# A change to a kernel

A Trainium2 kernel in raw Bass for eight cores. Each change is traced through the code before it is run; then its result is given, and at the end why.

## The inputs

From the reference program:

~~~python
D_MODEL = 2048
BATCH = 8
SEQ = 2048
DEPTH = 1
CHUNK = 64
SUB_CHUNK = 16
N_SUB = CHUNK // SUB_CHUNK
A_HEADS = 8
A_HEAD_DIM = 128
A_WIDTH = A_HEADS * A_HEAD_DIM
B_HEADS = 4
B_KEY_DIM = 128
B_VAL_DIM = 256
B_KEY_WIDTH = B_HEADS * B_KEY_DIM
B_VAL_WIDTH = B_HEADS * B_VAL_DIM
GK_RANK = 16
GATE_LOGIT_NORMALIZER = 16.0
IN_WIDTH = 4 * A_WIDTH + 2 * B_KEY_WIDTH + 2 * B_VAL_WIDTH + GK_RANK + 2 * D_MODEL
FFN_HIDDEN = -(-(8 * D_MODEL) // (3 * 256)) * 256
N_MOD = 6
EPS = 1e-6
kernel_name = "hgrn2_gla_parallel_hybrid_adaln"
def setup_inputs(seed: int = 0) -> dict:
    key = jax.random.key(seed)
    ks = jax.random.split(key, 20)
    D, L = D_MODEL, DEPTH
    def nrm(k, shape, s):
        return jax.random.normal(k, shape, jnp.float32) * s
    return {
        "x": nrm(ks[0], (BATCH, SEQ, D), 1.0),
        "c": nrm(ks[1], (BATCH, D), 1.0),
        "w_ada": nrm(ks[2], (L, D, N_MOD * D), 0.5 * D ** -0.5),
        "b_ada": nrm(ks[3], (L, N_MOD * D), 0.01),
        "norm1_w": 1.0 + nrm(ks[4], (L, D), 0.02),
        "w_in": nrm(ks[5], (L, D, IN_WIDTH), D ** -0.5),
        "w_gk2": nrm(ks[6], (L, GK_RANK, B_KEY_WIDTH), GK_RANK ** -0.5),
        "b_gk2": nrm(ks[7], (L, B_KEY_WIDTH), 0.01),
        "lb_param": nrm(ks[8], (L + 1, A_WIDTH), 0.5),
        "a_norm_w": 1.0 + nrm(ks[9], (L, A_HEAD_DIM), 0.02),
        "b_norm_w": 1.0 + nrm(ks[10], (L, B_VAL_DIM), 0.02),
        "w_up_a": nrm(ks[11], (L, A_WIDTH, D), A_WIDTH ** -0.5),
        "w_up_b": nrm(ks[12], (L, B_VAL_WIDTH, D), B_VAL_WIDTH ** -0.5),
        "w_o": nrm(ks[13], (L, D, D), D ** -0.5),
        "norm2_w": 1.0 + nrm(ks[14], (L, D), 0.02),
        "w_ffn_in": nrm(ks[15], (L, D, 2 * FFN_HIDDEN), D ** -0.5),
        "w_ffn_out": nrm(ks[16], (L, FFN_HIDDEN, D), FFN_HIDDEN ** -0.5),
        "final_norm_w": 1.0 + nrm(ks[17], (D,), 0.02),
    }
~~~

## The kernel

This version passes the check below. Parts that the changes do not touch are left out, as marked.

~~~python
import numpy as np
import concourse.bass as bass
import concourse.mybir as mybir
from concourse.bass_utils import run_bass_kernel_spmd
from contextlib import ExitStack
F32 = mybir.dt.float32
BF16 = mybir.dt.bfloat16
AF = mybir.ActivationFunctionType
ALU = mybir.AluOpType
D = 2048
T = 2048
ST = 1024
NST = T // ST
EPS = 1e-6
KB = 1024
NSLOT = 10
SM_BADA = 0
SM_N1 = 96
SM_N2 = 112
SM_NF = 128
SM_LB0 = 144
SM_LB1 = 152
SM_ANW = 160
SM_BNW = 161
SM_BGK = 163
SM_CT = 167
NSM = 183
HEADS = [('B', 0), ('A', 0), ('A', 1), ('B', 1), ('A', 2), ('A', 3), ('B', 2), ('A', 4), ('A', 5), ('B', 3), ('A', 6), ('A', 7)]
NSTEP = {'A': 8, 'B': 12, 'C': 8}
TAIL = {
    'A': [['T1'], ['A0', 'KV0'], ['A1'], ['O00', 'KV1'], ['N0'], ['O10'], ['N1'], []],
    'B': [['A0', 'KV0'], ['A1'], ['O00'], ['O01', 'KV1'], ['N0'], ['O10'], ['O11'], ['N1']],
# ... lines 33 to 40 stand in the diff
        mine = steps.setdefault(at, [])
        for _ in range(parts):
            if n % 4 == 0 and n > 0:
                mine.append(('turn', blk + n // 4 - 1))
            mine.append(('part', blk + n // 4, n % 4))
# ... lines 46 to 57 stand in the diff
class Count:
    def __init__(self, h, name):
        self.h = h
        self.name = name
        self.n = 0
        self.marks = {}
    def up(self, key=None, by=1):
        self.n += by
        if key is not None:
            self.marks[key] = self.n
        return by
    def at(self, key):
        return self.marks.get(key, 1) if Count.counting else self.marks[key]
    counting = False
class Uses:
    def __init__(self):
        self.n = 0
        self.at = {}
class NoIns:
    def then_inc(self, sem, by=1):
        return self
class NoEngine:
    def wait_ge(self, sem, value):
        return None
    def matmul(self, *a, **k):
        return NoIns()
    def transpose(self, *a, **k):
        return NoIns()
    def activation(self, *a, **k):
        return NoIns()
    def tensor_tensor(self, *a, **k):
        return NoIns()
    def tensor_scalar(self, *a, **k):
        return NoIns()
    def scalar_tensor_tensor(self, *a, **k):
        return NoIns()
    def tensor_copy(self, *a, **k):
        return NoIns()
# ... lines 96 to 101 left out
def build_nc():
# ... lines 103 to 120 left out
    with es:
        R1b = es.enter_context(nc.sbuf_tensor("R1", [128, 64 * KB // 4], F32))
        R23b = es.enter_context(nc.sbuf_tensor("R23", [128, 94 * KB // 4], F32))
        WRb = es.enter_context(nc.sbuf_tensor("WR", [128, NSLOT * 4 * KB // 4], F32))
        CSb = es.enter_context(nc.sbuf_tensor("CS", [128, 21 * KB // 4], F32))
        PBb = es.enter_context(nc.psum_tensor("PB", [128, 4096], F32))
        def mem(base, off, n, dt, parts=128):
            size = n * (2 if dt == BF16 else 4)
            ap = base[0:parts, off // 4:(off + size) // 4]
# ... lines 130 to 212 left out
        class SevenLong:
            def __init__(self, kh, keeps):
# ... lines 215 to 219 left out
                def place(n, k):
                    at = n * kh + k
                    return mem(WRb, FEW * 4096 + at * 1024, 512, BF16) if at < 16 else r23(56 * KB + (at - 16) * 1024, 512, BF16)
# ... lines 223 to 228 left out
                def temp(n):
                    return lambda k, m: (mem(WRb, FEW * 4096 + (n * kh + k) * 1024, m * 512, BF16) if n * kh + k < 16
# ... lines 231 to 296 left out
        product7 = sem("part_product_done")
# ... lines 298 to 300 left out
        every = [product7, act_seven, dve_seven, dve_sum, *full_pd, *free_pd, *full.values(), *free.values(), pe_sq, pe_ada, act_small, act_sq, act_norm, act_h,
                 act_front, act_tail, dve_small, dve_mod, dve_x, dve_h, dve_front, dve_state, dve_y, dve_mg, dve_res, dve_out]
        wsem = [es.enter_context(nc.semaphore(f"weights_landed_{i}")) for i in range(NSLOT)]
# ... lines 304 to 309 left out
        class Ring(Uses):
            def clear(self):
                self.size = NSLOT
                self.next = 0
                self.turn = [0] * NSLOT
                self.user = [None] * NSLOT
            def take(self, key):
                i = self.next if self.next < self.size else 0
                self.next = (i + 1) % self.size
# ... lines 319 to 321 left out
        ring = Ring()
# ... lines 323 to 366 left out
        def slot_ap(key, n, dt=BF16):
            return mem(WRb, ring.at.get(key, (0, 1))[0] * 4096, n, dt)
        def wait_loaded(e, key):
            i, turn = ring.at.get(key, (0, 1))
# ... lines 371 to 379 left out
        def pe_half(e, key, wkey, chunks, hf, each=None, width=128):
# ... lines 381 to 392 left out
        def pe_seven(e, key, prev, w1, w2, X, read_c, t1):
# ... lines 394 to 399 left out
            def part(name, out, lhs, rhs, first):
# ... lines 401 to 403 left out
                ins.then_inc(product7.h, product7.up((key, name)))
# ... lines 405 to 432 left out
            part('P4', C, a22, X.T['T4'], False)
# ... lines 434 to 447 left out
        def pe_squares(e, src, acc, key, first, last, halves=(0, 1)):
            for hf in halves:
                ins = e.matmul(bank(acc + hf), ones, H(src, hf), start=first, stop=last)
# ... lines 451 to 593 left out
        def pe_heads(e, s):
# ... lines 595 to 602 left out
            for i, (kind, h) in enumerate(HEADS):
                for slot in range(NSTEP[kind]):
# ... lines 605 to 610 left out
                    if s == 0 and (i, slot) in ADA_AT:
                        pe_ada_pd(e, blk)
                    elif s == 0 and (i, slot - 1) in ADA_AT:
                        pe_turn_pd(e, blk)
                        blk += 1
        def pe_merge(e, s):
# ... lines 617 to 631 left out
            for fc in range(2, 16):
# ... lines 633 to 635 left out
                if s == 0:
                    pe_ada_steps(e, ADA_MERGE[fc])
            back(15)
            if s == 0:
                pe_ada_steps(e, ADA_MERGE[16])
# ... lines 641 to 683 left out
        def weights_of(key):
            name = {'o7': 'o', 'fo7': 'fo'}[key[0]]
            return (name, *key[1:]), (name, *key[1:-1], key[-1] + 1)
        def pe_seven_add(e, X, key, two_ago, first):
# ... lines 688 to 690 left out
            def part(name, out, lhs, rhs, begins):
# ... lines 692 to 694 left out
                ins.then_inc(product7.h, product7.up((key, name)))
# ... lines 696 to 719 left out
            part('P4', B, w2[:, half:2 * half], X.T['T4'], False)
# ... lines 721 to 723 left out
        def pe_out(e, s):
# ... lines 725 to 741 left out
            pairs_left([('o7', s, fc) for fc in OUT7])
            for hf in range(2):
                for fc in range(OUT_LAST, 16):
# ... lines 745 to 759 left out
        def pe_ffn(e, s, before):
# ... lines 761 to 768 left out
            pull = iter(range(17)) if s + 1 < NST else iter(())
# ... lines 770 to 782 left out
            for q in range(4):
# ... lines 784 to 792 left out
                if plain_quarter(s, q):
# ... lines 794 to 805 left out
        def plain_quarter(s, q):
            return q == 3 and s + 1 < NST
# ... lines 808 to 824 left out
                    pe_squares(e, sqG[(fc - 1) % 2], B_T, ('g', s, fc - 1), fc == 1, False)
        def pe_fo_two(e, s, q):
            rows = actT[0:GROUP[q]]
            for hf in range(2):
                pe_half(e, ('fo', s, q, 0, hf), ('fo', s, q, 0), rows, hf, each=pe_hidden(e, s, q, hf))
            u = [pd_use(('fo', s, q, 1, hf)) for hf in range(2)]
            wait_pair_free(e, u[0])
            wait_loaded(e, ('fo', s, q, 1))
            w = slot_ap(('fo', s, q, 1), 2048)
            p = pair_of(u[0])
            for hf in (1, 0):
                for kc, row in enumerate(rows):
                    ins = e.matmul(bank(u[hf] % 4), w[:, kc * 128:(kc + 1) * 128], H(row, hf), start=kc == 0, stop=kc == len(rows) - 1)
                ins.then_inc(full_pd[p].h, full_pd[p].up(('fo', s, q, 1, hf)))
        def pe_fo_pair(e, s, q, n, extra):
            key = ('fo7', s, q, 2 + 2 * n)
            out_set[key] = out_banks(n, extra)
            if n == 1:
                wait_pd_read(e)
            pe_seven_add(e, seven_l[q], key, ('fo7', s, q, 2 * n - 2) if n > 1 else None, n == 0)
        def pairs_left(keys):
            first = (pd.n % 4) // 2
            odd = keys[-1] if len(keys) % 2 == 0 else keys[-2]
            left[first] = [(dve_seven, (odd, 'x12b'))]
            left[1 - first] = [(dve_seven, (odd, 'x21')), (dve_seven, (keys[-1], 'x21'))]
        def pe_fo(e, s, q):
            pe_fo_two(e, s, q)
            e.wait_ge(act_norm.h, act_norm.at(('rsD', s, 1)))
            for n in range(7):
                pe_fo_pair(e, s, q, n, (4, 5))
            pairs_left([('fo7', s, q, 2 + 2 * n) for n in range(7)])
        def pe_fo_squares(e, s, before):
            for fc, hf in before:
                key = ('g', s, fc, 1 if hf is None else hf)
                e.wait_ge(act_sq.h, act_sq.at(key))
                pe_squares(e, sqG[fc % 2], B_T, key, fc == 0, fc == 15, halves=(0, 1) if hf is None else (hf,))
        def pe_fo_last(e, s):
# ... lines 862 to 874 stand in the diff
            pe_fo_squares(e, s, before)
        def tensor_program(e):
            e.wait_ge(dve_small.h, dve_small.at('ones'))
            e.wait_ge(act_small.h, act_small.at('cond'))
            def turn(n):
                blk = OPEN[n]
                bank_use(B_O, ('turn', blk))
                wait_bank_free(e, B_O)
                wait_bank_read(e, B_S, ('ada', blk))
                pe_ada_turn(e, blk, bank(B_O), full[B_O], ('turn', blk))
            def add_chunks(g):
                for name in EARLY:
                    for hf in range(2):
                        key = (name, 0, 0, hf)
                        if g == 0:
                            e.wait_ge(csem[name], 16)
                            if name == 'k':
                                spare_use(B_T + hf, key)
                                e.wait_ge(act_norm.h, act_norm.at(('rsA',)))
                            else:
                                wait_pair_free(e, pd_use(key))
                        for c in range(4 * g, 4 * g + 4):
                            if name == EARLY[0] and hf == 0:
                                if c % 2 == 0:
                                    e.wait_ge(act_h.h, act_h.at(('h', 0, c)))
                                else:
                                    e.wait_ge(dve_h.h, dve_h.at(('h', 0, c)))
                            ins = e.matmul(pd_ap(key), early[name][:, c * 128:(c + 1) * 128], H(hT[c], hf), start=c == 0, stop=c == 15)
                        if g == 3:
                            done = full[B_T + hf] if name == 'k' else full_pd[pair_of(pd.at[key])]
                            ins.then_inc(done.h, done.up(key))
            for n, blk in enumerate(OPEN):
                bank_use(B_S, ('ada', blk))
                wait_bank_free(e, B_S)
                for kq in range(4):
                    pe_ada_part(e, blk, kq, B_S * 512, full[B_S], ('ada', blk))
                    if kq == 0 and n > 0:
# ... lines 912 to 1043 left out
        def act_heads(e, s):
            blk = 8
            for i, (kind, h) in enumerate(HEADS):
                for slot in range(NSTEP[kind]):
# ... lines 1048 to 1053 left out
                    if s == 0 and (i, slot) in ADA_AT:
# ... lines 1055 to 1061 left out
        def act_merge(e, s):
# ... lines 1063 to 1073 left out
            def gates7(fc):
# ... lines 1075 to 1080 left out
                e.wait_ge(product7.h, product7.at((key, 'P2')))
# ... lines 1082 to 1096 left out
            for fc in range(2, 16):
                if s == 0:
                    act_ada_steps(e, ADA_MERGE[fc])
                gates7(fc)
            if s == 0:
                act_ada_steps(e, ADA_MERGE[16])
        def act_p1(e, key, dst):
            e.wait_ge(product7.h, product7.at((key, 'P1')))
            e.activation(out=dst, in_=seven_bank(key, 0), func=AF.Copy).then_inc(act_seven.h, act_seven.up((key, 'p1')))
        def act_out(e, s):
            def square(fc):
                if fc >= 2:
                    e.wait_ge(pe_sq.h, pe_sq.at(('o', s, fc - 2, 1)))
                out_written(e, s, fc, 1)
                e.activation(out=sqD[fc % 2], in_=xres[fc], func=AF.Square).then_inc(act_sq.h, act_sq.up(('o', s, fc, 1)))
            for n, fc in enumerate(OUT7):
# ... lines 1113 to 1115 left out
                if n == 0:
                    square(0)
                e.wait_ge(product7.h, product7.at((key, 'P1')))
                e.activation(out=B, in_=A, func=AF.Copy).then_inc(act_seven.h, act_seven.up((key, 'seed')))
                square(fc - 2 if n > 0 else 1)
                if n > 0:
                    square(fc - 1)
            square(OUT_LAST - 2)
            square(OUT_LAST - 1)
            for hf in range(2):
                for fc in range(OUT_LAST, 16):
                    two = (fc - 2, 1) if hf == 0 and fc < OUT_LAST + 2 else (fc - 2, hf) if fc >= OUT_LAST + 2 else (14 + fc % 2, 0)
                    e.wait_ge(pe_sq.h, pe_sq.at(('o', s, *two)))
                    wait_evicted(e, ('o', s, fc, hf))
                    e.activation(out=H(sqD[fc % 2], hf), in_=H(xres[fc], hf), func=AF.Square).then_inc(act_sq.h, act_sq.up(('o', s, fc, hf)))
                    if hf == 1:
                        act_norm2(e, s, 0, NORM2[fc - OUT_LAST])
        def out_written(e, s, fc, hf):
            if 2 <= fc < OUT_LAST:
# ... lines 1135 to 1150 left out
        def act_ffn(e, s):
# ... lines 1152 to 1168 left out
            def gate7(jj):
# ... lines 1170 to 1175 left out
                e.wait_ge(product7.h, product7.at((key, 'P2')))
# ... lines 1177 to 1181 left out
            one = iter(range(17)) if s + 1 < NST else iter(())
            two = iter(range(17, 33)) if s + 1 < NST else iter(())
# ... lines 1184 to 1197 left out
            for q in range(4):
                for j in range(3 if q == 0 else 0, GROUP[q]):
                    if q == 0 and s == 0:
                        act_ada_steps(e, ADA_FFN.get(j, ()))
                    gate7(G0[q] + j)
                    if takes_input(q, j):
                        ahead(one)
                if plain_quarter(s, q):
                    for fc in range(16):
                        ahead(two)
                        if fc >= 2:
                            e.wait_ge(pe_sq.h, pe_sq.at(('g', s, fc - 2)))
                        wait_evicted(e, ('fo', s, 3, fc, 1))
                        e.activation(out=sqG[fc % 2], in_=xres[fc], func=AF.Square).then_inc(act_sq.h, act_sq.up(('g', s, fc)))
                elif q < 3:
                    for n in range(7):
                        act_fo_seed(e, s, q, n)
                else:
                    act_fo_last(e, s)
            if s + 1 < NST:
                act_gk_low(e, s + 1)
                e.wait_ge(pe_sq.h, pe_sq.at(('g', s, 15)))
                act_rsqrt(e, rsG, pq, D, ('rsG', s))
        def wait_seed(e, n, plain, pairs):
            if n < 2:
                wait_evicted(e, (*plain, n, 1))
            else:
                e.wait_ge(dve_seven.h, dve_seven.at(((pairs, *plain[1:], 2 * n - 2 if n > 2 else 4), 'x21')))
        def act_fo_seed(e, s, q, n):
            key = ('fo7', s, q, 2 + 2 * n)
            A, _, B = (bank(b) for b in out_set.get(key, (0, 0, 0)))
            wait_seed(e, n, ('fo', s, q), 'fo7')
            e.wait_ge(product7.h, product7.at((key, 'P1')))
            e.activation(out=B, in_=A, func=AF.Copy).then_inc(act_seven.h, act_seven.up((key, 'seed')))
        def act_fo_last(e, s):
            def square(fc):
                if fc >= 2:
# ... lines 1235 to 1262 stand in the diff
                wait_evicted(e, ('fo', s, 3, fc, 1 if fc < 2 else hf))
        def scalar_program(e):
            e.wait_ge(csem['smalls'], 16)
            e.wait_ge(dve_small.h, dve_small.at('ones'))
            e.activation(out=condw.rearrange("p (k w) -> p k w", w=32)[:, :, 0:1], in_=sm(SM_CT, 16).rearrange("p (k o) -> p k o", o=1),
                         func=AF.Silu).then_inc(act_small.h, act_small.up('cond'))
            e.wait_ge(dve_small.h, dve_small.at('lbt'))
            e.activation(out=lb, in_=lbt, func=AF.Sigmoid).then_inc(act_small.h, act_small.up('lb'))
            e.wait_ge(act_small.h, act_small.n)
            e.activation(out=omlb, in_=lb, func=AF.Identity, bias=1.0, scale=-1.0).then_inc(act_small.h, act_small.up())
            e.wait_ge(act_small.h, act_small.n)
            e.activation(out=fsc, in_=omlb, func=AF.Identity, scale=0.5).then_inc(act_small.h, act_small.up('fsc'))
            e.activation(out=nanw, in_=sm(SM_ANW), func=AF.Identity, scale=-1.0).then_inc(act_small.h, act_small.up('nanw'))
            e.activation(out=nbgk, in_=sm(SM_BGK, 4), func=AF.Identity, scale=-1.0).then_inc(act_small.h, act_small.up('nbgk'))
            e.wait_ge(act_small.h, act_small.n)
            def row(n):
                blk = OPEN[n]
                e.wait_ge(full[B_S].h, full[B_S].at(('ada', blk)))
                e.activation(out=row_of(blk), in_=bank(B_S), func=AF.Copy).then_inc(free[B_S].h, free[B_S].up())
            for n in range(2):
                for c in range(8 * n, 8 * n + 8):
                    if c >= 2:
                        e.wait_ge(pe_sq.h, pe_sq.at(('a', c - 2)))
                    e.wait_ge(x0sem[c // 2], 16)
                    e.activation(out=sqA0[c % 2], in_=xall[c], func=AF.Square).then_inc(act_sq.h, act_sq.up(('a', c)))
                row(n)
            e.wait_ge(pe_sq.h, pe_sq.at(('a', 15)))
            act_rsqrt(e, rsA, pq, D, ('rsA',))
            for g in range(4):
                e.wait_ge(dve_mod.h, dve_mod.at(('a1', g)))
                for c in range(4 * g, 4 * g + 4, 2):
                    e.wait_ge(dve_x.h, dve_x.at(('a', c)))
                    e.activation(out=hT[c], in_=xall[c], func=AF.Identity, bias=col(mod, c), scale=col(a1, c)).then_inc(
                        act_h.h, act_h.up(('h', 0, c)))
                if g < 3:
                    row(2 * g + 2)
                    row(2 * g + 3)
# ... lines 1300 to 1313 left out
        def dve_front_part(e, s, i, slot):
# ... lines 1315 to 1337 left out
            else:
                if slot == 3:
# ... lines 1340 to 1342 left out
                    for f in range(2):
                        dve_self(e, dve_front)
                        v4 = H(F2, f).rearrange("p (b two t) -> p b two t", two=2, t=64)
# ... lines 1346 to 1378 left out
        def dve_step(e, s, i, step):
# ... lines 1380 to 1385 left out
            elif step[:2] == 'KV':
# ... lines 1387 to 1389 left out
                dve_self(e, dve_state)
                e.tensor_copy(out=state(0), in_=pers_of(i) if hf == 0 else state(nch)).then_inc(dve_state.h, dve_state.up())
                e.wait_ge(full[B_O].h, full[B_O].at((step, s, i)))
                e.wait_ge(dve_front.h, dve_front.at(('ebl', s, i, 1)))
                hh = nch // 2
                last = {}
                for ci in range(nch):
                    last[kv_place(C, nch * hf + ci, ci)[0]] = ci
                for ci in range(nch):
                    c = nch * hf + ci
                    bk, sl = kv_place(C, c, ci)[:2]
                    dve_self(e, dve_state)
                    ins = e.scalar_tensor_tensor(out=state(ci + 1), in0=state(ci), scalar=col(S.ebl, c), in1=bank(bk)[:, sl * dv:(sl + 1) * dv],
                                                 op0=ALU.mult, op1=ALU.add)
                    if last[bk] == ci:
                        ins.then_inc(free[bk].h, free[bk].up())
                        wait_bank_read(e, bk, (step, s, i))
                    else:
                        ins.then_inc(dve_state.h, dve_state.up())
                    if ci == hh - 1:
                        dve_self(e, dve_state)
                        e.tensor_copy(out=S_bf[:, 0:hh * dv], in_=state(0, hh)).then_inc(dve_state.h, dve_state.up(('sbf', s, i, hf, 0)))
                e.tensor_copy(out=S_bf[:, hh * dv:nch * dv], in_=state(hh, hh)).then_inc(dve_state.h, dve_state.up(('sbf', s, i, hf, 1)))
                if hf == 1:
                    e.tensor_copy(out=pers_of(i), in_=state(nch)).then_inc(dve_state.h, dve_state.up())
        def dve_norm(e, s, i, hf):
            kind, h = HEADS[i]
            S = set_of(i)
            ne = geom(i)[1]
            for ec in range(ne):
                e.wait_ge(act_tail.h, act_tail.at(('rstd', s, i, hf)))
                dve_self(e, dve_y)
                e.tensor_tensor(out=t_t, in0=o_sb[ec if ne > 1 else hf], in1=rstd_t, op=ALU.mult).then_inc(dve_y.h, dve_y.up())
                dve_self(e, dve_y)
                wait_evicted(e, ('g%d' % ec, s, i, 1))
                nw = nanw if kind == 'A' else col(sm(SM_BNW, 2), ec)
                y = yT[h] if kind == 'A' else yT[8 + 2 * h + ec]
# ... lines 1427 to 1433 stand in the diff
                dve_out.h, dve_out.up(('out', s, fc)))
# ... lines 1435 to 1445 stand in the diff
                        for fc in [next(ends) for _ in range(FINISH[slot])]:
                            dve_whole(e, s - 1, fc)
                    while due:
                        dve_norm(e, s, *due.pop(0))
                    if i > 0:
                        for step in TAIL[HEADS[i - 1][0]][slot] if slot < 8 else ():
                            dve_step(e, s, i - 1, step)
                            if step[0] == 'N':
                                due.append((i - 1, int(step[1])))
                    if s == 0 and (i, slot - 1) in ADA_AT:
                        dve_turn_pd(e, blk)
                        blk += 1
        def dve_t(e, key, X, name, a, b, op):
            e.tensor_tensor(out=X.WT[name], in0=a, in1=b, op=op).then_inc(dve_sum.h, dve_sum.up((key, name)))
        def dve_s(e, key, w1, w2, X, name):
            half = X.kh * 128
            a11, a12 = slot_ap(w1, 2 * half)[:, 0:half], slot_ap(w1, 2 * half)[:, half:2 * half]
            a21, a22 = slot_ap(w2, 2 * half)[:, 0:half], slot_ap(w2, 2 * half)[:, half:2 * half]
            if name == 'S3':
                wait_loaded(e, w1)
                wait_loaded(e, w2)
                out, x, y, op = X.S3, a11, a21, ALU.subtract
            elif name == 'S1':
                out, x, y, op = a21, a21, a22, ALU.add
                e.wait_ge(dve_sum.h, dve_sum.at((key, 'S3')))
            elif name == 'S2':
                out, x, y, op = X.S2, a21, a11, ALU.subtract
                e.wait_ge(dve_sum.h, dve_sum.at((key, 'S1')))
            else:
                out, x, y, op = X.S4, a12, X.S2, ALU.subtract
                e.wait_ge(dve_sum.h, dve_sum.at((key, 'S2')))
            e.tensor_tensor(out=out, in0=x, in1=y, op=op).then_inc(dve_sum.h, dve_sum.up((key, name)))
        def dve_u2(e, key, X, n):
            e.wait_ge(act_seven.h, act_seven.at((key, 'p1')))
            e.wait_ge(product7.h, product7.at((key, 'P6')))
            e.tensor_tensor(out=X.U2[n % 2], in0=seven_bank(key, 1), in1=X.U2[n % 2], op=ALU.add).then_inc(dve_seven.h, dve_seven.up((key, 'u2')))
        def dve_u3(e, key, X, n):
            e.wait_ge(product7.h, product7.at((key, 'P7')))
            dve_self(e, dve_seven)
            e.tensor_tensor(out=X.U3, in0=seven_bank(key, 2), in1=X.U2[n % 2], op=ALU.add).then_inc(dve_seven.h, dve_seven.up((key, 'u3')))
        def dve_c22(e, key, X):
            e.wait_ge(product7.h, product7.at((key, 'P5')))
            e.wait_ge(dve_seven.h, dve_seven.at((key, 'u3')))
            e.tensor_tensor(out=X.U3, in0=seven_bank(key, 3), in1=X.U3, op=ALU.add).then_inc(dve_seven.h, dve_seven.up((key, 'c22')))
        def dve_c21(e, key, X, n, mark):
            e.wait_ge(product7.h, product7.at((key, 'P4')))
            e.tensor_tensor(out=seven_bank(key, 2), in0=seven_bank(key, 2), in1=X.U2[n % 2], op=ALU.add).then_inc(dve_seven.h, dve_seven.up((key, mark)))
        def dve_c12(e, key, X, n):
            e.wait_ge(product7.h, product7.at((key, 'P3')))
# ... lines 1495 to 1512 left out
        def dve_merge(e, s):
# ... lines 1514 to 1554 left out
            for fc in range(2, 16):
# ... lines 1556 to 1560 left out
                if s == 0:
                    dve_ada_steps(e, ADA_MERGE[fc])
# ... lines 1563 to 1565 left out
            if s == 0:
                dve_ada_steps(e, ADA_MERGE[16])
# ... lines 1568 to 1581 left out
        def dve_out7_operands(e, s):
            X, key = seven_o, ('o7', s, OUT7[0])
            e.wait_ge(product7.h, product7.at((('m', s, 15), 'P3')))
# ... lines 1585 to 1593 left out
        def dve_seven_add(e, X, key, nxt, gate, wait_x, between=None):
            fc = key[-1]
            A, Dd, B = (bank(b) for b in out_set.get(key, (0, 0, 0)))
            def add(name, part, out, f, hf, after=None):
                e.wait_ge(product7.h, product7.at((key, part)))
# ... lines 1599 to 1606 left out
                    if key[0] == 'f':
                        dve_s(e, key, ('fg', *key[1:]), ('fu', *key[1:]), seven_f, name)
                    else:
                        dve_s(e, key, *weights_of(key), X, name)
            sums(key, 'S4')
            add('x22a', 'P5', Dd, fc + 1, 1)
            add('x12a', 'P6', B, fc, 1)
            add('x11', 'P2', A, fc, 0)
            if between is not None:
                between()
            add('x22b', 'P7', B, fc + 1, 1, 'x22a')
            if nxt is not None:
                sums(nxt, 'S3', 'S1')
            add('x12b', 'P3', Dd, fc, 1, 'x12a')
            if nxt is not None:
                sums(nxt, 'S2')
            add('x21', 'P4', B, fc + 1, 0)
        def dve_fo(e, s, q):
            X, first = seven_l[q], ('fo7', s, q, 2)
            def make(name):
                for out, a, b, op in X.make[name]:
                    ins = e.tensor_tensor(out=out, in0=a, in1=b, op=op)
                ins.then_inc(dve_sum.h, dve_sum.up((first, name)))
                e.wait_ge(dve_sum.h, dve_sum.at((first, name)))
            def whole(fc):
                wait_product(e, ('fo', s, q, fc, 1))
                key = ('fo', s, q, fc, 0)
                dve_gated(e, s, q, fc)
                e.scalar_tensor_tensor(out=xres[fc], in0=pd_ap(key, 1024), scalar=col(mod, 80 + fc), in1=xres[fc], op0=ALU.mult, op1=ALU.add).then_inc(
                    read_of(key).h, read_of(key).up(by=2))
            e.wait_ge(dve_seven.h, dve_seven.n)
            make('T3')
            make('T2')
            whole(0)
            for name in ('S3', 'S1'):
                dve_s(e, first, *weights_of(first), X, name)
            wait_product(e, ('fo', s, q, 1, 0))
# ... lines 1644 to 1650 stand in the diff
                dve_seven_add(e, X, key, nxt, 80, lambda f: dve_gated(e, s, q, f), (lambda: whole(1)) if n == 0 else None)
        def dve_gated(e, s, q, fc):
            if s == 0 and q == 0 and fc % 4 == 0:
                wait_bank_read(e, B_O, ('turn', 20 + fc // 4))
# ... lines 1655 to 1666 stand in the diff
                dve_finish(e, s, fc, hf)
        def dve_finish(e, s, fc, hf):
            if fc == 0:
                e.wait_ge(act_norm.h, act_norm.at(('rsG', s, hf)))
            fo_written(e, s, fc, hf)
            e.scalar_tensor_tensor(out=H(xres[fc], hf), in0=H(xres[fc], hf), scalar=sm(SM_NF + fc), in1=H(rsG, hf), op0=ALU.mult, op1=ALU.mult).then_inc(
                dve_out.h, dve_out.up(('out', s, fc, hf)))
        def dve_norm2(e, s, hf, n):
            for _ in range(n):
                k = norm2_at.get(('dve', s, hf), 0)
                norm2_at[('dve', s, hf)] = k + 1
                if 1 <= k <= 16:
                    c = k - 1
                    if c == 0:
                        e.wait_ge(act_norm.h, act_norm.at(('rsD', s, hf)))
                    if c >= 4:
                        e.wait_ge(act_h.h, act_h.at(('h2', s, hf, c - 4)))
                    out_written(e, s, c, hf)
                    e.tensor_tensor(out=tmE[c % 4], in0=H(xres[c], hf), in1=H(rsD, hf), op=ALU.mult).then_inc(dve_res.h, dve_res.up(('tm', s, hf, c)))
        def dve_ffn(e, s):
            def times(j, hf=None):
                if hf is None:
                    wait_evicted(e, ('fg', s, j, 1))
                    wait_product(e, ('fu', s, j, 1))
                    key = ('fu', s, j, 0)
                    e.tensor_tensor(out=actT[j], in0=pd_ap(key, 1024), in1=sg, op=ALU.mult).then_inc(read_of(key).h, read_of(key).up(by=2))
                else:
                    wait_evicted(e, ('fg', s, j, hf))
                    key = ('fu', s, j, hf)
                    wait_product(e, key)
                    e.tensor_tensor(out=H(actT[j], hf), in0=pd_ap(key), in1=H(sg, hf), op=ALU.mult).then_inc(read_of(key).h, read_of(key).up())
            X = seven_f
            first = ('f', s, 3)
            def sums(jj, *names):
                for name in names:
                    dve_s(e, ('f', s, jj), ('fg', s, jj), ('fu', s, jj), X, name)
            def local(jj):
# ... lines 1704 to 1709 left out
            def pair7(jj, begins, ends):
# ... lines 1711 to 1716 left out
                if not ends:
                    sums(jj + 1, 'S3', 'S1')
                dve_c22(e, key, X)
                if not ends:
# ... lines 1721 to 1726 left out
                if ends:
# ... lines 1728 to 1747 left out
            pull = iter(range(16)) if s + 1 < NST else iter(())
# ... lines 1749 to 1756 left out
            for q in range(4):
# ... lines 1758 to 1761 left out
                if plain_quarter(s, q):
# ... lines 1763 to 1772 left out
        def vector_program(e):
# ... lines 1774 to 1811 left out
            for s in range(NST):
# ... lines 1813 to 1820 left out
                for hf in range(2):
                    for fc in range(OUT_LAST, 16):
                        dve_out_part(e, s, fc, hf)
                        if hf == 1:
                            dve_norm2(e, s, 0, NORM2[fc - OUT_LAST])
                dve_ffn(e, s)
        def load(e, key, src, n, sem_, last, dt=BF16):
            i = ring.take(key)
            if ring.user[i] is not None:
                c, k = ring.user[i]
                e.wait_ge(c.h, c.at(k))
            e.dma_start(out=slot_ap(key, n, dt), in_=src).then_inc(wsem[i], 16)
            ring.user[i] = (sem_, last)
        def load_seven(e, key, src, of):
            load(e, key, src, 2048, product7, (of, 'P3'))
        def load_up(e, key, src):
            load(e, key, src, 1024, full[5], (*key, 1))
        def load_tile(e, key, src, n=2048):
            last = (*key, 1)
            load(e, key, src, n, full_pd[pair_of(pd.at[last])], last)
# ... lines 1841 to 1843 left out
        def gpsimd_program(e):
# ... lines 1845 to 1853 left out
            for s in range(NST):
                blk = 8
                for i, (kind, h) in enumerate(HEADS):
# ... lines 1857 to 1860 left out
                    for n, (name, at) in enumerate(tiles):
                        if s == 0 and i == 0 and name in EARLY:
                            continue
                        load_tile(e, (name, s, i), w_in_d[at])
                        if s == 0 and (i, 2 * n) in ADA_AT:
                            load_ada(e, blk, full_pd[pair_of(pd.at[('ada', blk)])], ('ada', blk))
                            blk += 1
                def back(fc):
                    load_up(e, ('ub', s, fc), w_upb_d[fc])
                    load_up(e, ('ua', s, fc), w_upa_d[fc])
                for fc in range(2):
                    load_tile(e, ('ma', s, fc), w_in_d[56 + fc])
                    load_tile(e, ('mb', s, fc), w_in_d[72 + fc])
                back(0)
                back(1)
                for fc in range(2, 16):
                    load_seven(e, ('ma', s, fc), w_in_d[56 + fc], ('m', s, fc))
                    load_seven(e, ('mb', s, fc), w_in_d[72 + fc], ('m', s, fc))
                    if fc > 2:
                        back(fc - 1)
                    if s == 0:
                        load_ada_steps(e, ADA_MERGE[fc])
                back(15)
                for fc in range(16):
                    if 2 <= fc < OUT_LAST:
                        load(e, ('o', s, fc), w_o_d[fc], 2048, product7, (('o7', s, fc // 2 * 2), 'P4'))
                    else:
                        load_tile(e, ('o', s, fc), w_o_d[fc])
                one = iter(range(17)) if s + 1 < NST else iter(())
                two = iter(range(17, 33)) if s + 1 < NST else iter(())
                def ahead(parts):
                    for k in parts:
                        if k < 16:
                            load(e, ('x', s + 1, 0, k), xT[k, :, (s + 1) * ST:(s + 2) * ST], 1024, pe_sq, ('n', k), F32)
                        elif k > 16:
                            c = k - 17
                            load(e, ('x', s + 1, 1, c), xT[c, :, (s + 1) * ST:(s + 2) * ST], 1024, act_h, ('h', s + 1, c), F32)
                        return
                for t in range(6):
                    load_tile(e, (('fg', 'fu')[t % 2], s, t // 2), w_fi_d[(t % 2) * 44 + t // 2])
# ... lines 1901 to 1910 stand in the diff
                        load_seven(e, ('fu', s, jj), w_fi_d[44 + jj], ('f', s, jj))
                        if takes_input(q, j):
                            ahead(one)
                        elif q == 0 and s == 0:
                            load_ada_steps(e, ADA_FFN.get(jj, ()))
# ... lines 1916 to 1922 stand in the diff
                        else:
                            load(e, key, src, n, product7, (('fo7', s, q, fc // 2 * 2), 'P4'))
                        if plain_quarter(s, q):
                            ahead(two)
        def sync_program(e):
            e.dma_start(out=cm, in_=cst_d[:, 640:1152]).then_inc(csem['cm'], 16)
            e.dma_start(out=smalls, in_=smalls_d[:, :]).then_inc(csem['smalls'], 16)
            e.dma_start(out=wgk2, in_=wgk2_d[:, :]).then_inc(csem['wgk2'], 16)
            for pair in range(8):
                e.dma_start(out=r23(pair * 8192, 2048, F32), in_=x0_d[pair]).then_inc(x0sem[pair], 16)
            for s in range(NST):
                tok = slice(s * ST, (s + 1) * ST)
                e.wait_ge(product7.h, product7.at((('m', s, 15), 'P3')))
                for fc in range(8):
                    e.dma_start(out=xres[fc], in_=xT[fc, :, tok]).then_inc(xsem[fc], 16)
                for fc in range(8, 16):
                    if fc == 8:
# ... lines 1940 to 1946 stand in the diff
                    for hf in range(2):
                        part = slice(s * ST + hf * 512, s * ST + hf * 512 + 512)
                        for fc in range(16):
                            e.wait_ge(dve_out.h, dve_out.at(('out', s, fc, hf)))
                            e.dma_start(out=outT[fc, :, part], in_=H(xres[fc], hf)).then_inc(osem[fc], 16)
            for fc in range(16):
                e.wait_ge(osem[fc], 16 * (NST + 1))
        def programs(pe, act, dve, pool, sp):
            for c in every:
                c.n = 0
            pd.n = 0
            ring.clear()
            for b in banks.values():
                b.n = 0
            norm2_at.clear()
            spare.clear()
            left.clear()
            tensor_program(pe)
            scalar_program(act)
            vector_program(dve)
            gpsimd_program(pool)
            sync_program(sp)
        Count.counting = True
        none = NoEngine()
        programs(none, none, none, none, none)
        Count.counting = False
        programs(nc.tensor, nc.scalar, nc.vector, nc.gpsimd, nc.sync)
    return nc
def _colchunks(W):
    K, N = W.shape
    return np.ascontiguousarray(W.reshape(K // 128, 128, N // 128, 128).transpose(2, 1, 0, 3)).reshape(N // 128, 128, (K // 128) * 128)
def _pcol(v):
    return np.ascontiguousarray(v.reshape(-1, 128).T)
def make_consts():
    ident = np.eye(128, dtype=np.float32)
    j = np.arange(128)[:, None]
    i = np.arange(128)[None, :]
# ... lines 1984 to 2038 left out
~~~

## The check

Each version is built for the chip and then run in the instruction-level simulator with its race detector on. The run must end, and the outputs must be finite and agree with the reference within bounds. A version can fail by a data race, a semaphore race, a deadlock, NaN or inf, wrong values, a read of memory that it has not written, or a refusal by the build. The simulator fills memory that was never written with NaN and refuses most reads of bytes that still belong to an earlier tile. The race detector takes semaphore waits and drains, with what follows from them, as order. Queue order serves between TensorE's matmuls and transposes, except in the row-tile case below; on another engine it does not order a compute instruction's write after an earlier compute instruction's read, whatever the distance. It also counts as data races, when nothing orders them, two engines on one PSUM bank and 32-partition quadrant, reads included; two matmuls from different row tiles of one tiling mode into one bank and quadrant; and two Pool instructions in which different Q7 cores both read or both write the same 16 partitions, the cores being counted from each operand's start partition. A wait on an engine's compute instruction covers its earlier compute instructions. Most reads of SBUF or PSUM bytes last written under another tensor's name are refused, padding included.

## Change 1, to the kernel above

~~~diff
--- before.py
+++ after.py
@@ -33,8 +33,9 @@
 }
 OUT7 = [2, 4, 6, 8]
 OUT_LAST = 10
+FO_LAST = 8
 NORM2 = [1, 3, 3, 3, 4, 4]
-ADA_AT = [(1, 0), (2, 4), (3, 8), (5, 0), (6, 4), (7, 4), (9, 0), (10, 0)]
+ADA_AT = [(1, 4), (2, 4), (3, 8), (5, 0), (6, 4), (7, 4), (9, 0), (10, 4)]
 def ada_steps(blk, counts):
     steps, n = {}, 0
     for at, parts in counts:
@@ -46,12 +47,13 @@
             n += 1
     mine.append(('turn', blk + n // 4 - 1))
     return steps
-ADA_MERGE = ada_steps(16, [(fc, 2) for fc in range(2, 8)] + [(fc, 1) for fc in range(8, 16)] + [(16, 0)])
+ADA_MERGE = ada_steps(16, [(fc, 1) for fc in range(2, 10)] + [(fc, 2) for fc in range(10, 16)] + [(16, 0)])
 ADA_FFN = ada_steps(21, [(j, 2) for j in range(3, 8)] + [(8, 1), (9, 1), (10, 0)])
 GROUP = [12, 12, 10, 10]
 G0 = [0, 12, 24, 34]
 FEW = 6
-FINISH = [2, 3, 2, 0, 1, 1, 0, 1, 2, 2, 2, 0]
+FINISH = [2, 3, 3, 0, 1, 1, 0, 1, 2, 2, 1, 0]
+FINAL = [5, 6, 7, 4, 0, 1, 2, 3, 8, 9, 10, 11, 12, 13, 14, 15]
 OPEN = [4, 0, 5, 1, 6, 2, 7, 3]
 EARLY = ['v0', 'v1', 'k']
 OWN = {'A': {6: ['V0']}, 'B': {8: ['V0'], 9: ['V1'], 10: ['K']}, 'C': {}}
@@ -862,13 +864,13 @@
             pe_fo_two(e, s, 3)
             wait_banks_67(e)
             before = [(0, None), (1, None)]
-            for n in range(4):
+            for n in range(3):
                 pe_fo_pair(e, s, 3, n, (6, 7))
                 pe_fo_squares(e, s, before)
                 before = [(2 + 2 * n, None), (3 + 2 * n, None)]
-            pairs_left([('fo7', s, 3, 2 + 2 * n) for n in range(4)])
+            pairs_left([('fo7', s, 3, 2 + 2 * n) for n in range(3)])
             for hf in range(2):
-                for fc in range(OUT_LAST, 16):
+                for fc in range(FO_LAST, 16):
                     pe_half(e, ('fo', s, 3, fc, hf), ('fo', s, 3, fc), actT[0:GROUP[3]], hf)
                     pe_fo_squares(e, s, before)
                     before = [(fc, hf)]
@@ -1235,28 +1237,28 @@
                     e.wait_ge(pe_sq.h, pe_sq.at(('g', s, fc - 2, 1)))
                 fo_written(e, s, fc, 1)
                 e.activation(out=sqG[fc % 2], in_=xres[fc], func=AF.Square).then_inc(act_sq.h, act_sq.up(('g', s, fc, 1)))
-            for n in range(4):
+            for n in range(3):
                 if n == 0:
                     square(0)
                 act_fo_seed(e, s, 3, n)
                 square(2 * n if n > 0 else 1)
                 if n > 0:
                     square(2 * n + 1)
-            square(8)
-            square(9)
+            square(FO_LAST - 2)
+            square(FO_LAST - 1)
             for hf in range(2):
-                for fc in range(OUT_LAST, 16):
-                    two = (fc - 2, 1) if hf == 0 and fc < OUT_LAST + 2 else (fc - 2, hf) if fc >= OUT_LAST + 2 else (14 + fc % 2, 0)
+                for fc in range(FO_LAST, 16):
+                    two = (fc - 2, 1) if hf == 0 and fc < FO_LAST + 2 else (fc - 2, hf) if fc >= FO_LAST + 2 else (14 + fc % 2, 0)
                     e.wait_ge(pe_sq.h, pe_sq.at(('g', s, *two)))
                     fo_written(e, s, fc, hf)
                     e.activation(out=H(sqG[fc % 2], hf), in_=H(xres[fc], hf), func=AF.Square).then_inc(act_sq.h, act_sq.up(('g', s, fc, hf)))
-                    if hf == 1 and fc == OUT_LAST:
+                    if hf == 1 and fc == FO_LAST:
                         e.wait_ge(pe_sq.h, pe_sq.at(('g', s, 15, 0)))
                         act_rsqrt(e, H(rsG, 0), bank(B_T), D, ('rsG', s, 0))
             e.wait_ge(pe_sq.h, pe_sq.at(('g', s, 15, 1)))
             act_rsqrt(e, H(rsG, 1), bank(B_T + 1), D, ('rsG', s, 1))
         def fo_written(e, s, fc, hf):
-            if 2 <= fc < OUT_LAST:
+            if 2 <= fc < FO_LAST:
                 key = ('fo7', s, 3, fc // 2 * 2)
                 e.wait_ge(dve_seven.h, dve_seven.at((key, 'x12b' if fc % 2 == 0 else 'x21')))
             else:
@@ -1427,7 +1429,7 @@
                 e.scalar_tensor_tensor(out=H(y, hf), in0=t_t, scalar=nw, in1=H(S.G[ec], hf), op0=ALU.mult, op1=ALU.mult).then_inc(
                     dve_y.h, dve_y.up(('y', s, i, hf, ec)))
         def dve_whole(e, s, fc):
-            if fc == 0:
+            if fc == FINAL[0]:
                 e.wait_ge(act_norm.h, act_norm.at(('rsG', s)))
             wait_evicted(e, ('fo', s, 3, fc, 1))
             e.scalar_tensor_tensor(out=xres[fc], in0=xres[fc], scalar=sm(SM_NF + fc), in1=rsG, op0=ALU.mult, op1=ALU.mult).then_inc(
@@ -1435,11 +1437,11 @@
         def dve_heads(e, s):
             blk = 8
             due = []
-            ends = iter(range(16))
+            ends = iter(FINAL)
             for i, (kind, h) in enumerate(HEADS):
                 for slot in range(NSTEP[kind]):
-                    if s > 0 and i == 1 and slot == 0:
-                        for k in range(16):
+                    if s > 0 and i == 1 and slot in (0, 4):
+                        for k in FINAL[0:4] if slot == 0 else FINAL[4:16]:
                             e.wait_ge(osem[k], 16 * s)
                     dve_front_part(e, s, i, slot)
                     if s > 0 and i == 0:
@@ -1644,7 +1646,7 @@
             make('T1')
             dve_s(e, first, *weights_of(first), X, 'S2')
             make('T4')
-            last = 7 if q < 3 else 4
+            last = 7 if q < 3 else (FO_LAST - 2) // 2
             for n in range(last):
                 key = ('fo7', s, q, 2 + 2 * n)
                 nxt = ('fo7', s, q, 4 + 2 * n) if n + 1 < last else ('f', s, G0[q + 1]) if q < 3 else None
@@ -1655,12 +1657,12 @@
         def dve_fo_last(e, s):
             due = [(fc, 0) for fc in range(16)]
             for hf in range(2):
-                for fc in range(OUT_LAST, 16):
+                for fc in range(FO_LAST, 16):
                     key = ('fo', s, 3, fc, hf)
                     wait_product(e, key)
                     e.scalar_tensor_tensor(out=H(xres[fc], hf), in0=pd_ap(key), scalar=col(mod, 80 + fc), in1=H(xres[fc], hf), op0=ALU.mult, op1=ALU.add).then_inc(
                         read_of(key).h, read_of(key).up())
-                    if hf == 1 and fc >= OUT_LAST + 2:
+                    if hf == 1 and fc >= FO_LAST + 2:
                         for _ in range(2 if fc < 15 else 0):
                             dve_finish(e, s, *due.pop(0))
             for fc, hf in due + [(fc, 1) for fc in range(16)]:
@@ -1901,10 +1903,10 @@
                 for q in range(4):
                     for j in range(3 if q == 0 else 0, GROUP[q]):
                         jj = G0[q] + j
-                        if q > 0 and j == 3:
+                        if q > 0 and j == 2:
                             for i in range(FEW, NSLOT):
                                 ring.user[i] = (product7, (('fo7', s, q - 1, 14), 'P4'))
-                            ring.size = NSLOT
+                            ring.size, ring.next = NSLOT, FEW
                         elif j == GROUP[q] - 2 and not plain_quarter(s, q):
                             ring.size = FEW
                         load_seven(e, ('fg', s, jj), w_fi_d[jj], ('f', s, jj))
@@ -1916,7 +1918,7 @@
                     for fc in range(16):
                         key = ('fo', s, q, fc)
                         src, n = w_fo_d[fc, :, G0[q] * 128:(G0[q] + GROUP[q]) * 128], GROUP[q] * 128
-                        if plain_quarter(s, q) or fc == 0 or (q == 3 and fc >= OUT_LAST):
+                        if plain_quarter(s, q) or fc == 0 or (q == 3 and fc >= FO_LAST):
                             load_tile(e, key, src, n)
                         elif fc == 1:
                             load(e, key, src, n, full_pd[pair_of(pd.at[(*key, 0)])], (*key, 0))
@@ -1940,7 +1942,7 @@
                         e.wait_ge(full[5].h, full[5].at(('ua', s, 15, 1)))
                     e.dma_start(out=xres[fc], in_=xT[fc, :, tok]).then_inc(xsem[fc], 16)
                 if s + 1 < NST:
-                    for fc in range(16):
+                    for fc in FINAL:
                         e.wait_ge(dve_out.h, dve_out.at(('out', s, fc)))
                         e.dma_start(out=outT[fc, :, tok], in_=xres[fc]).then_inc(osem[fc], 16)
                 else:
~~~

### Trace

1. The hunks, in the diff's order.
   - `FO_LAST = 8`: new constant for the last down-projection quarter.
   - `ADA_AT`: two entries move from slot 0 to slot 4. Touches ring loads, pd banks and turns.
   - `ADA_MERGE`: part counts per fc are reordered. Touches B_S, B_O and ring loads.
   - `FINISH`, `FINAL`: counts and order of the final scaling of `xres` for strip 0.
   - `pe_fo_last`: three seven-product pairs instead of four; plain tiles start at fc 8.
   - `act_fo_last`, `fo_written`: the same bound, for squares and `rsG`.
   - `dve_whole`, `dve_heads`: the `rsG` wait moves to `FINAL[0]`; the `osem` waits are split between slots 0 and 4 of head 1.
   - `dve_fo`, `dve_fo_last`: `last` becomes 3; plain tiles start at fc 8.
   - Pool: slots 6 to 9 reopen at j == 2 with `ring.next = FEW`; plain `fo` tiles start at fc 8.
   - `sync_program`: strip 0 stores follow `FINAL`.

2. `ADA_AT`. Heads 1 and 10 are kind A, with 8 steps, so slots 4 and 5 both exist. The Pool tests `(i, 2 * n)`, so n = 2 loads the block after the third tile, as at (2, 4) and (7, 4). PE accumulates at slot 4; PE and DVE turn at slot 5. The eight entries keep their order, so blk still runs 8 to 15 on every engine. This closes.

3. `ADA_MERGE`. Old total: 6·2 + 8·1 = 20. New total: 8·1 + 6·2 = 20. `ada_steps` puts one part in each of fc 2..9 (n = 0..7), then n = 8, 9 at fc 10 and n = 18, 19 at fc 15. Turns fall at fc 6 (blk 16), fc 10 (17), fc 12 (18), fc 14 (19) and 16 (20). Could ACT reach a row before PE has filled it? `act_ada_steps` runs ahead of `gates7(fc)`. At fc 14, block 19's parts are at n = 12..15, which PE issued at fc 12 and 13, since turn 19 precedes n = 16. The Pool, PE, ACT and DVE all read the same dictionary. No order is inverted in the printed lines.

4. `FINISH` and `FINAL`. 2+3+3+0+1+1+0+1+2+2+1+0 = 16, with 12 entries for the 12 steps of head 0. `FINAL` is a permutation of 0..15. `dve_whole` first meets fc = 5, which is `FINAL[0]`, so `act_norm.at(('rsG', s))` is waited for before any use of `rsG`. The sync loop waits on `('out', s, fc)` in the same order in which DVE posts them, and `osem[fc]` is indexed by fc. Count and order close.

5. The split `osem` waits. At i == 1, slot 0, DVE waits only for stores 5, 6, 7 and 4; the other twelve are waited for at slot 4. Does anything written in slots 0 to 3 lie over `xres` rows other than 4 to 7? `TAIL['B']` runs A0, KV0, A1, O00, O01 and KV1 in those slots; N0 becomes due at slot 4 and writes `yT` at slot 5, after the second wait. The addresses of `state`, `S_bf`, `o_sb` and the head sets are in lines 231 to 296, which are left out. This stays open, as a possible race only.

6. Three pairs in the last quarter. PE runs n = 0, 1, 2, which is fc 2..7. DVE's `last = (8 - 2) // 2 = 3` gives the same keys, with `nxt` None after n = 2. ACT seeds n = 0..2. `pairs_left` gets three keys, an odd length, so `odd = keys[-2]` (n = 1) and the last key is n = 2. With the seven keys of `pe_fo` the same branch picks n = 5 and n = 6, the same parities. The Pool sends fc 2..7 through `(('fo7', s, q, fc // 2 * 2), 'P4')`, and fc 6 and 7 map to key 6, which PE issues. These bounds agree.

7. ACT squares. n = 0: squares 0 and 1; n = 1: 2 and 3; n = 2: 4 and 5; then 6 and 7. In the half loop, fc 8 and 9 at hf 0 wait for `('g', s, 6, 1)` and `('g', s, 7, 1)`; fc 8 and 9 at hf 1 wait for (14, 0) and (15, 0). `fo_written` sends fc 2..7 to `dve_seven` marks and the rest to `wait_evicted`. `dve_fo_last` pops two entries at each of fc 10..14, ten in all, and its remaining list covers the rest. The first pop comes at hf 1, fc 10, after ACT has been given fc 8 at hf 1 and so can reach the `rsG` half 0 step. These close.

8. The Pool's reopening at j == 2. Slots 6 to 9 get `(product7, (('fo7', s, q - 1, 14), 'P4'))`. The quarter before has seven pairs, so key 14 exists. Does jumping to slot 6 make a load wait on work that needs that load? In strip 1 the next four loads are fg and fu of j = 2 and 3; in strip 0 an `ahead` load comes after fu of j = 2, so fu of j = 3 is the fifth. The wait is on the preceding quarter's last pair, whose DVE companion needs only j = 0 of the new quarter, loaded earlier. Slot 0 comes next with its own recorded user. In the worst case that is the load just before the jump, fu of j = 1, whose product does not need j = 3 or 4. This closes.

9. Ring slots in quarter 3 of strip 1, where `plain_quarter(1, 3)` is false because s + 1 = 2 = NST. At j = 2, size = 10 and next = 6. Twelve loads for j = 2..7 take 6, 7, 8, 9, 0, 1, 2, 3, 4, 5, 6, 7, leaving next = 8. At j = 8 the line `elif j == GROUP[q] - 2 and not plain_quarter(s, q): ring.size = FEW` sets size 6, and `i = self.next if self.next < self.size else 0` gives slot 0. fg8, fu8, fg9 and fu9 take 0..3. Then fo fc 0 takes 4 and fc 1 takes 5; fc 2..7 take 0..5; fc 8..13 take 0..5; fc 14 takes 0 and fc 15 takes 1. No printed line between raises the size, and there is no `ahead` load at s = 1.

10. Who frees slot 0 for fc 14? fc 8 went through `load_tile`, whose user is `full_pd` at `last = (*key, 1)`, which is `('fo', 1, 3, 8, 1)`. So the Pool's fc 14 load waits, by `e.wait_ge(c.h, c.at(k))`, for fc 8's product at hf 1.

11. When does PE issue that product? The loop is `for hf in range(2): for fc in range(FO_LAST, 16):`. At hf 0 it runs fc 8, 9, ..., 13, then fc 14, which multiplies by weights `('fo', 1, 3, 14)`. The body of `pe_half` is left out, but its weights come from that slot and must have landed. fc 8 at hf 1 comes only after fc 14 and 15 at hf 0. Thus PE waits for fc 14's load, the Pool waits for fc 8 at hf 1, and fc 8 at hf 1 is behind PE's wait.

12. Could the wait be met early? `full_pd` counts upwards in PE issue order, and the mark of (8, 1) is taken after those of the hf 0 pass. The Trainium skill's page on TensorE says that matmuls complete in program order, so the count cannot reach it beforehand. In the old code the two-pass set was fc 10..15, six tiles, exactly the six slots, each loaded once. Eight tiles held through both passes do not fit six slots.

13. Weighing. The cycle of steps 9 to 11 is met on every schedule: Pool at fc 14, PE at hf 0 fc 14, with ACT, DVE and sync then starved of later products. The open point of step 5 would show earlier in strip 1, but only if hidden addresses overlap, which no printed line shows. The forecast is a deadlock in the last down-projection quarter of strip 1.

Verdict before the run: it deadlocks (chance of passing: 3 in 100).

### Result

The version deadlocked.

~~~text
DeadlockException: Deadlock detected!
simulate(): machine quiescent with 5 timeline(s) still parked — deadlock:
  Core 0: PE waits for PL, PL waits for PE.
  Core 0: PE is stuck at I-21139 (EventSemaphore, just before kernel.py:393): weights_landed_0 (Sem134) is 1296 and must be >= 1312. PL I-33530 (DMACopy, kernel.py:1834) would add 16, but comes 1 instruction after I-33529, where PL is stuck.
  Core 0: PL is stuck at I-33529 (EventSemaphore, just before kernel.py:1834): product_full_0 (Sem100) is 198 and must be >= 199. PE I-21176 (Matmult, kernel.py:393) would add 1, but comes 37 instructions after I-21139, where PE is stuck; 3 more instructions would add to it.
  Core 0: DVE is stuck at I-32048 (EventSemaphore, just before kernel.py:1663): product_full_1 (Sem101) is 196 and must be >= 197. PE I-21149 (Matmult, kernel.py:393) would add 1, but comes 10 instructions after I-21139, where PE is stuck; 5 more instructions would add to it.
  Core 0: SP is stuck at I-33612 (EventSemaphore, just before kernel.py:1953): output_scaled (Sem129) is 16 and must be >= 17. DVE I-32060 (TensorScalarPtr, kernel.py:1674) would add 1, but comes 12 instructions after I-32048, where DVE is stuck; 31 more instructions would add to it.
  Core 0: ACT is stuck at I-24413 (EventSemaphore, just before kernel.py:1254): product_read_1 (Sem103) is 196 and must be >= 197. DVE I-32049 (TensorScalarPtr, kernel.py:1663) would add 1, but comes 1 instruction after I-32048, where DVE is stuck; 5 more instructions would add to it.
~~~

## Trying a fix

Steps 9 to 12 found it. `weights_landed_0` at 1296, needing 1312, is fc 14's load; `product_full_0` at 198, needing 199, is fc 8's hf 1 product, 37 instructions behind PE's wait. Two retained tiles need slots 6 and 7, freed after the last pair's `P4`.

~~~diff
--- before.py
+++ after.py
@@ -1919,4 +1919,8 @@
                         key = ('fo', s, q, fc)
                         src, n = w_fo_d[fc, :, G0[q] * 128:(G0[q] + GROUP[q]) * 128], GROUP[q] * 128
+                        if q == 3 and fc == FO_LAST and not plain_quarter(s, q):
+                            for i in range(FEW, NSLOT):
+                                ring.user[i] = (product7, (('fo7', s, q, FO_LAST - 2), 'P4'))
+                            ring.size = NSLOT
                         if plain_quarter(s, q) or fc == 0 or (q == 3 and fc >= FO_LAST):
                             load_tile(e, key, src, n)
~~~

At fc 8 the ring stands at slot 0 and reopens to ten slots, so fc 8 to 15 take slots 0 to 7 once each. Slots 6 and 7 wait only for pair 6's `P4`, which PE issues before either pass, so the cycle is gone. The risks are a left-out buffer still live in slots 6 and 7, and the open address question of step 5. The earlier quarters' reopening on `P4` makes the first unlikely. Chance of passing: 85 in 100.

The patched version passed the check.

The run confirms that this cycle is gone and that no printed check fails on the seven-product buffers in slots 6 and 7; their extent lies partly in left-out lines, so reuse after `P4` was inferred from the earlier reopening. The patched version was not run on a chip. The patch cures the fault and gives up no part of the change. Slots 8 and 9 reopen too but receive no later load.

## Why change 1 failed

A load must not wait for a use that can come only after an instruction that needs that load. Here fc 8's product at hf 1 does not read tile 14, but it stands in PE's queue behind the matmuls that do. This follows from the code: it is a cycle of waits that no schedule opens, so a chip would hang too (not run). Before the change, the tiles kept for both passes were exactly as many as the slots of the reduced ring, so no slot was asked for twice.

The trace in hindsight. The forecast was right, and steps 9 to 11 decided it: slot 0 for tile 14, its user, and the pass order.

Step 11 rested on the left-out body of `pe_half`; the message confirms that PE waits there for the load.

Step 5 left open the split `osem` waits over hidden addresses. The patched version keeps those lines unchanged and passes, which settles the doubt for the simulator only. The hunks closed in steps 2, 3, 4, 6, 7 and 8 also stand in the patched version, though no run tested any of them alone.

To carry over. When a change lengthens a loop that passes twice over ring-loaded tiles, count the tiles held until the second pass against the ring's size at that point, and check whether any load's recorded user lies behind the instruction that needs the load.
